# A change to a kernel

A Trainium2 kernel in raw Bass. Each change is traced through the code before it is run; then its result is given, and at the end why.

## The inputs

From the reference program:

~~~python
D_MODEL = 2048
BATCH = 1
SEQ = 512
DEPTH = 1
DEC_BATCH = 8
DEC_SEQ = 8
PAST_LEN = 2048
PAGE_SIZE = 128
N_HEADS = 8
QK_NOPE_DIM = 128
QK_ROPE_DIM = 64
V_HEAD_DIM = 128
Q_RANK = 512
KV_RANK = 256
MLA_WIDTH = N_HEADS * V_HEAD_DIM
MLA_SCALE = (QK_NOPE_DIM + QK_ROPE_DIM) ** -0.5
ROPE_THETA = 10000.0
Q_BLOCK = 128
POOL_GROUPS = 4
POOL_WINDOWS = (2, 4, 8, 16)
POOL_GROUP_DIM = 128
POOL_WIDTH = POOL_GROUPS * POOL_GROUP_DIM
POOL_STATE_LEN = 15
MEM_TOKENS = 256
MEM_HEADS = 4
MEM_HEAD_DIM = 128
MEM_WIDTH = MEM_HEADS * MEM_HEAD_DIM
D_MIX = MLA_WIDTH + POOL_WIDTH + MEM_WIDTH
D_IN = Q_RANK + KV_RANK + QK_ROPE_DIM + POOL_WIDTH + MEM_WIDTH + D_MIX
SPLIT_POINTS = (Q_RANK, Q_RANK + KV_RANK, Q_RANK + KV_RANK + QK_ROPE_DIM,
                Q_RANK + KV_RANK + QK_ROPE_DIM + POOL_WIDTH,
                Q_RANK + KV_RANK + QK_ROPE_DIM + POOL_WIDTH + MEM_WIDTH)
RMS_EPS = 1e-6
kernel_name = "hymba_mla_pool_memory_decode_step"
~~~

The reference program's inputs, by name, type and shape:

~~~text
x_prompt: float32 [1, 512, 2048]
x_sample: float32 [8, 8, 2048]
mem_prompt: float32 [1, 256, 2048]
cache_ckv: float32 [1, 160, 128, 256]
cache_krope: float32 [1, 160, 128, 64]
page_table: int32 [8, 16]
state_pool: float32 [1, 8, 15, 512]
cache_mem_k: float32 [1, 8, 256, 4, 128]
cache_mem_v: float32 [1, 8, 256, 4, 128]
attn_norm: float32 [1, 2048]
mem_norm: float32 [1, 2048]
w_in: float32 [1, 2048, 3904]
q_a_norm: float32 [1, 512]
w_q_b: float32 [1, 512, 8, 192]
kv_a_norm: float32 [1, 256]
w_k_b: float32 [1, 256, 8, 128]
w_v_b: float32 [1, 256, 8, 128]
w_pool: float32 [1, 4, 128, 128]
pool_scale: float32 [1, 512]
w_mem_kv: float32 [1, 2048, 1024]
w_out: float32 [1, 2048, 2048]
final_norm: float32 [2048]
~~~

## The kernel

This version passes the check below. Parts that the changes do not touch are left out, as marked.

~~~python
import math
from contextlib import ExitStack
import numpy as np
import concourse.bass as bass
from concourse import mybir
F32 = mybir.dt.float32
F32R = mybir.dt.float32r
I32 = mybir.dt.int32
ALU = mybir.AluOpType
ACT = mybir.ActivationFunctionType
AX = mybir.AxisListType.X
P = 128
D = 2048
SEQ = 512
DB, DS = 8, 8
NS = DB * DS
T = SEQ + NS
TH = T // 2
# ... lines 19 to 22 left out
NH, NOPE, ROPE, DV = 8, 128, 64, 128
QR, KVR = 512, 256
KV = KVR + ROPE
SCALE = (NOPE + ROPE) ** -0.5
# ... lines 27 to 45 left out
def f32(ap):
    return ap.bitcast(F32)
# ... lines 48 to 57 left out
def unit_width(u):
    return KV * len(kv_rows(u)) if u < KV_UNITS else SLOT
# ... lines 60 to 76 left out
    def sem(self, name):
        one = self.held.enter_context(self.nc.semaphore(name))
        self.used.append(one)
        return one
# ... lines 81 to 94 left out
def load_units(sp, a, s, u0, u1):
    for u in range(u0, u1):
        if u >= RAW:
            sp.wait_ge(s.w_used, u - RAW + 1)
        dst = s.wraw[:, u % RAW, 0:unit_width(u)]
        i, r = divmod(u - KV_UNITS, 3)
        if u < KV_UNITS:
            src = a["w_kv"][u][:, 0:unit_width(u)]
        elif i >= MIXED:
            src = a["w_feat"][u - BASE]
        elif r == 2:
            src = a["w_feat"][i]
        else:
            src = a["w_mem_kv"][P * (2 * i + r):P * (2 * i + r) + P, :]
        sp.dma_start(dst, src).then_inc(s.w_landed[u % RAW], 16)
def hi_slot(s, u):
    n = (u + HI - 1) % HI if u < FIRST else u % SPL
    return s.whi[:, n, :] if n < SPL else s.whx[:]
def hi_free(eng, s, u):
    before = u - (HI if u < FIRST + SPL else SPL)
    if before >= 0:
        eng.wait_ge(s.w_used, before + 1)
def split_hi(act, s, u0, u1, lo=0):
    for u in range(u0, u1):
        act.wait_ge(s.w_landed[u % RAW], 16 * (u // RAW + 1))
        hi_free(act, s, u)
        w = unit_width(u)
        act.activation(hi_slot(s, u)[:, lo:w], s.wraw[:, u % RAW, lo:w], ACT.Copy).then_inc(s.w_hi, 1)
def split_lo(dve, s, u0, u1, lo=0):
    for u in range(u0, u1):
        dve.wait_ge(s.w_hi, u + 1)
        w = unit_width(u)
        dve.tensor_tensor(s.wlo[:, u % RAW, lo:w], s.wraw[:, u % RAW, lo:w], f32(hi_slot(s, u)[:, lo:w]),
                          ALU.subtract).then_inc(s.w_lo, 1)
def wait_split(pe, s, u):
    pe.wait_ge(s.w_hi, u + 1)
    pe.wait_ge(s.w_lo, u + 1)
def split_pair(s, u):
    return hi_slot(s, u), s.wlo[:, u % RAW, :]
X_CHUNKS = ((0, 1), (1, 2), (2, 4), (4, 8), (8, 12), (12, 16))
ROWS = TT + 2
FIRST_X, WARM = 2 * P, 12
ROUND_ROWS = ((2,), (3, 4), (), (5,), (6,), (), (), ())
def leave(eng, s):
    eng.drain().then_inc(s.left, 1)
def enter(eng, s, stages, units):
    eng.wait_ge(s.left, 4 * stages)
    eng.wait_ge(s.w_used, units)
def front_stage(nc, a, s, block):
    with ExitStack() as ctx:
        sem = s.sem
        xraw, xhi, xlo, gx = s.xraw, s.xhi, s.xlo, s.gx
        at = Map(nc, 0)
        memkv, xnat = at("memkv", [P, 2, 2 * MW]), at("x_nat", [P, 2, D])
        gmem, rm = at("g_mem", [P, KD]), at("rm", [P, 16])
        wpr, wph, wpl = at("w_pool_raw", [P, GR, P]), at("w_pool_hi", [P, GR, P], F32R), at("w_pool_lo", [P, GR, P], F32R)
        gkv, cos, sin = at("g_kv", [P, KVR]), at("cos", [P, TT, 32]), at("sin", [P, TT, 32])
        icnt, psc, rx = at("inv_count", [P, GR, UPAD]), at("pool_scale", [P, GR]), at("rx", [P, 8, TT])
        s.whx = at("w_hi_more", [P, SLOT], F32R)
        U = at("u_ext", [P, GR, ULEN])
        mem = at.at
        mraw, mhi = at("mem_raw", [P, KD, MT]), at("mem_hi", [P, KD, MT], F32R)
        mlo = place(nc, mem, "mem_lo", [P, KD, MT], F32R)
        at = Map(nc, mem)
        dhi, dlo = at("diff_hi", [P, T], F32R), at("diff_lo", [P, T], F32R)
        po = at("pool_out", [P, GR, T])
        xs = s.zq_lo[:].rearrange("p k t -> p (k t)")[:, 0:KD * 2 * NS].rearrange("p (k t) -> p k t", k=KD)
        wins = s.qm[:].rearrange("p h t -> p (h t)")
        s0, s1 = wins[:, 0:ULEN], wins[:, ULEN:2 * ULEN]
        us = wins[:, 2 * ULEN:2 * ULEN + GR * NS].rearrange("p (g t) -> p g t", g=GR)
        rbc, gt, th = s.rbc, s.gt, s.th
        wide = gt[:].rearrange("p a t -> p (a t)")
        k4 = ctx.enter_context(nc.psum_tensor("kv_acc", [P, 4, 512], F32))
        z = ctx.enter_context(nc.psum_tensor("z_acc", [P, 2, 2, 512], F32))
        def by_seq(ap):
            return ap[:, UPAD + SEQ:ULEN].rearrange("p (b t) -> p b t", t=UEXT)
        def halves(ap):
            return ap.rearrange("p (a b) -> p a b", a=2)
        xt_landed, memx = [sem(f"p_xt{i}") for i in range(len(X_CHUNKS))], [sem(f"p_memx{i}") for i in range(4)]
        x_hi, m_hi, m_lo, gx_in, gx0_in, kv_raw = sem("p_xhi"), sem("p_mhi"), sem("p_mlo"), sem("p_gmem"), sem("p_gx"), sem("p_kvraw")
        m_chain, m_root, evac, evac_v, ident = sem("p_mchain"), sem("p_mroot"), sem("p_evac"), sem("p_evac_v"), sem("p_ident")
        tab, xn = sem("p_tables"), [sem("p_xn0"), sem("p_xn1")]
        x_lo, sq, chain, root = sem("p_xlo"), sem("p_sq"), sem("p_chain"), sem("p_root")
        kv_z, kv_sq, kv_n, rope, prep = sem("p_kvz"), sem("p_kvsq"), sem("p_kvn"), sem("p_rope"), sem("p_prep")
        diag, bc, bc_out, z_out = sem("p_diag"), sem("p_bc"), sem("p_bc_out"), sem("p_z_out")
        u_ready, win, diff, pooled, pool_out = sem("p_u"), sem("p_win"), sem("p_diff"), sem("p_pooled"), sem("p_pool_out")
        tail, tail_sb, st_in = sem("p_tail"), sem("p_tail_sb"), sem("p_state_in")
        x0_hi, x0_lo = sem("p_x0hi"), sem("p_x0lo")
        w0_in, w0_hi, w0_lo, xs_hi, xs_lo, kv_low = sem("p_w0in"), sem("p_w0hi"), sem("p_w0lo"), sem("p_xshi"), sem("p_xslo"), sem("p_kvlow")
        wp_in, wp_hi, wp_lo, bent, gated, out = sem("p_wp_in"), sem("p_wp_hi"), sem("p_wp_lo"), sem("p_bent"), sem("p_gated"), s.stored[1]
        def rows(i):
            return P if i < TT - 1 else NS
        def kv_bank(i):
            return k4[:, i, 0:KV] if i < 4 else z[:, 1, 0, 0:KV]
        def m_acc(i, j):
            return z[:, i, j, :]
        def zacc(j):
            return z[:, j % 2, :, 0:TH] if j >= GR else k4[:, 2 * (j % 2):2 * (j % 2) + 2, 0:TH]
        def unit_rows(c):
            rows_ = kv_rows(c)
            return slice(rows_[0], rows_[-1] + 1)
        s.front_sums = zacc(FRONT - 1)
        assert FRONT - 1 == QA[-1]
        @block.sync
        def _(sp):
            def x_chunk(c):
                k0, k1 = X_CHUNKS[c]
                sp.dma_start(xraw[:, k0:k1, :], a["xT"][:, k0:k1, :]).then_inc(xt_landed[c], 16)
            def mem_chunk(c):
                sp.dma_start(mraw[:, 4 * c:4 * c + 4, :], a["memT"][:, 4 * c:4 * c + 4, :]).then_inc(memx[c], 16)
            x_chunk(0)
            sp.dma_start(gx[:], a["attn_norm_c"]).then_inc(gx0_in, 16)
            sp.dma_start(s.wraw[:, 0, KV:unit_width(0)], a["w_kv"][0][:, KV:unit_width(0)]).then_inc(s.w_landed[0], 16)
            x_chunk(2)
            load_units(sp, a, s, 1, 2)
            x_chunk(3)
            load_units(sp, a, s, 2, 4)
            x_chunk(4)
            sp.dma_start(gmem[:], a["mem_norm_c"]).then_inc(gx_in, 16)
            x_chunk(5)
            load_units(sp, a, s, 4, 5)
            mem_chunk(0)
            load_units(sp, a, s, 5, feat_unit(0) + 1)
            for i in range(1, MIXED):
                if i in (1, 3, 5):
                    mem_chunk((i + 1) // 2)
                load_units(sp, a, s, mem_unit(2 * i), feat_unit(i) + 1)
                if i == 1:
                    sp.dma_start(s0[:, 0:GR * DB * STATE], a["state_t"]).then_inc(st_in, 16)
                    for dst, src in ((psc[:], a["pool_scale_c"]),
                                     (icnt[:], a["inv_count"]), (cos[:], a["cos_t"]), (sin[:], a["sin_t"]),
                                     (gkv[:], a["kv_a_norm"].to_broadcast([P, KVR]))):
                        sp.dma_start(dst, src).then_inc(tab, 16)
                if i == 2:
                    sp.dma_start(wpr[:], a["w_pool_t"]).then_inc(wp_in, 16)
            load_units(sp, a, s, BASE + MIXED, BASE + MIXED + RAW - 1)
            sp.wait_ge(evac, 2)
            sp.wait_ge(evac_v, 2)
            sp.dma_start(a["o_mk"].rearrange("(i p) c -> p i c", p=P), memkv[:, :, 0:MW]).then_inc(s.stored[0], 16)
            sp.dma_start(a["o_mv"].rearrange("(i p) c -> p i c", p=P), memkv[:, :, MW:2 * MW]).then_inc(s.stored[0], 16)
            sp.wait_ge(kv_n, TT)
            sp.wait_ge(rope, 6)
            for dst, src in (
                    (a["o_ckv_p"].rearrange("(i p) c -> p i c", p=P), s.kvn[:, 0:4, 0:KVR]),
                    (a["o_kr_p"].rearrange("(i p) c -> p i c", p=P), s.kvn[:, 0:4, KVR:KV]),
                    (a["o_ckv_s"], s.kvn[0:NS, 4, 0:KVR]), (a["o_kr_s"], s.kvn[0:NS, 4, KVR:KV]),
                    (a["o_pool_s"][:, 0:STATE - DS, :], a["state_pool"][:, DS:STATE, :])):
                sp.dma_start(dst, src).then_inc(out, 16)
            load_units(sp, a, s, BASE + MIXED + RAW - 1, BASE + 18)
            sp.wait_ge(tail_sb, 2)
            sp.dma_start(a["o_pool_p"], xnat[0:STATE, 0, 0:GR * P]).then_inc(out, 16)
            for b in range(DB):
                sp.dma_start(a["o_pool_s"][b, STATE - DS:STATE, :],
                             xnat[DS * b:DS * b + DS, 1, 0:GR * P]).then_inc(out, 16)
            for g in range(GR):
                load_units(sp, a, s, BASE + 18 + 2 * g, BASE + 20 + 2 * g)
                sp.wait_ge(gated, 2 * g + 2)
                sp.dma_start(s.spill[GATE_TILE[g]], gt[:, g % GT, :]).then_inc(s.spilled[g % GT], 16)
            sp.wait_ge(out, 16 * (6 + DB))
            sp.wait_ge(s.stored[0], 32)
            leave(sp, s)
        @block.gpsimd
        def _(pool):
            pool.memset(s.ident[:], 0.0).then_inc(ident, 1)
            pool.memset(s.ones[:], 1.0).then_inc(ident, 1)
            pool.memset(rx[:], 1.0).then_inc(prep, 1)
            pool.memset(s.kvn[:, 4, :], 0.0).then_inc(prep, 1)
            pool.wait_ge(ident, 2)
            pool.affine_select(out=s.ident[:], in_=s.ident[:], compare_op=ALU.not_equal, fill=1.0,
                               base=0, pattern=[[-1, P]], channel_multiplier=1).then_inc(ident, 1)
            pool.wait_ge(st_in, 16)
            pool.memset(U[:, :, 0:UPAD], 0.0).then_inc(prep, 1)
            for g in range(GR):
                src = s0[:, DB * STATE * g:DB * STATE * (g + 1)].rearrange("p (b t) -> p b t", t=STATE)
                pool.tensor_copy(by_seq(U[:, g, :])[:, :, 0:STATE], src).then_inc(prep, 1)
            pool.wait_ge(kv_z, TT)
            pool.wait_ge(tab, 16 * 5)
            k1, k2 = s.kvn[:, :, KVR:KVR + 32], s.kvn[:, :, KVR + 32:KV]
            t = [wide[:, 640 + 160 * j:800 + 160 * j].rearrange("p (i c) -> p i c", i=TT) for j in range(4)]
            pool.tensor_tensor(t[0], k1, cos[:], ALU.mult).then_inc(rope, 1)
            pool.tensor_tensor(t[1], k2, sin[:], ALU.mult).then_inc(rope, 1)
            pool.tensor_tensor(t[2], k1, sin[:], ALU.mult).then_inc(rope, 1)
            pool.tensor_tensor(t[3], k2, cos[:], ALU.mult).then_inc(rope, 1)
            pool.wait_ge(rope, 4)
            pool.tensor_tensor(k1, t[0], t[1], ALU.subtract).then_inc(rope, 1)
            pool.tensor_tensor(k2, t[2], t[3], ALU.add).then_inc(rope, 1)
            n = 0
            for g in range(GR):
                pool.wait_ge(u_ready, 4 * (g + 1))
                if g == 0:
                    pool.wait_ge(prep, 3 + GR)
                else:
                    pool.wait_ge(diff, g)
                cur, nxt, other = U[:, g, :], s0, s1
                lo = 0
                for level in range(g + 1):
                    sh = 1 << level
                    lo += sh
                    pool.tensor_tensor(nxt[:, lo:ULEN], cur[:, lo:ULEN], cur[:, lo - sh:ULEN - sh],
                                       ALU.add).then_inc(win, 1)
                    n += 1
                    pool.wait_ge(win, n)
                    cur, nxt, other = nxt, other, nxt
            for g, j in enumerate(PGATE):
                pool.wait_ge(bent, g + 1)
                pool.wait_ge(pool_out, g + 1)
                v = gt[:, g % GT, :]
                pool.tensor_tensor(po[:, g, :], po[:, g, :], v, ALU.mult).then_inc(gated, 1)
                pool.wait_ge(gated, 2 * g + 1)
                pool.tensor_tensor(v, po[:, g, :], th[:], ALU.mult).then_inc(gated, 1)
            pool.wait_ge(gated, 2 * GR)
            leave(pool, s)
        @block.scalar
        def _(act):
            def row_source(r):
                return a["x"][P * r:P * r + rows(r), :] if r < TT else a["mem"][P * (r - TT):P * (r - TT) + P, :]
            def row_count(r):
                return rows(r) if r < TT else P
            def load_row(r):
                act.dma_start(xnat[0:row_count(r), r % 2, :], row_source(r)).then_inc(xn[r % 2], 16)
            def square_row(r):
                m = row_count(r)
                act.wait_ge(xn[r % 2], 16 * (r // 2 + 1))
                e = xnat[0:m, r % 2, :]
                total = rx[0:m, 0, r:r + 1] if r < TT else rm[0:m, r - TT:r - TT + 1]
                act.activation(e, e, ACT.Square, accum_out=total).then_inc(sq, 1)
                act.wait_ge(sq, r + 1)
                if r + 2 < ROWS:
                    load_row(r + 2)
            def memory_hi(k):
                act.wait_ge(memx[k // 4], 16)
                act.activation(mhi[:, k, :], mraw[:, k, :], ACT.Identity, scale=gmem[:, k:k + 1]).then_inc(m_hi, 1)
                split_hi(act, s, mem_unit(k), mem_unit(k) + 1)
            act.dma_start(s.wraw[:, 0, 0:KV], a["w_kv"][0][:, 0:KV]).then_inc(w0_in, 16)
            k0, k1 = X_CHUNKS[1]
            act.dma_start(xraw[:, k0:k1, :], a["xT"][:, k0:k1, :]).then_inc(xt_landed[1], 16)
            act.wait_ge(prep, 1)
            act.activation(rx[:, 2, :], rx[:, 0, :], ACT.Sqrt).then_inc(root, 1)
            act.wait_ge(w0_in, 16)
            act.activation(hi_slot(s, 0)[:, 0:KV], s.wraw[:, 0, 0:KV], ACT.Copy).then_inc(w0_hi, 1)
            act.wait_ge(gx0_in, 16)
            for c, (k0, k1) in enumerate(X_CHUNKS):
                if c == 1:
                    act.wait_ge(s.w_landed[0], 16)
                    act.activation(hi_slot(s, 0)[:, KV:2 * KV], s.wraw[:, 0, KV:2 * KV], ACT.Copy).then_inc(w0_hi, 1)
                act.wait_ge(xt_landed[c], 16)
                for k in range(k0, k1):
# ... lines 342 to 348 stand in the diff
                    if k == 1:
                        split_hi(act, s, 0, 1, 2 * KV)
                    if k in (12, 13):
                        load_row(k - 12)
                    if k % KV_K == KV_K - 1 or k == KD - 1:
                        act.wait_ge(x_hi, k + 1)
                        part = unit_rows(k // KV_K)
                        act.activation(xs[:, part, 0:NS], f32(xhi[:, part, SEQ:T]), ACT.Copy).then_inc(xs_hi, 1)
                    if k == 15:
                        square_row(0)
            act.wait_ge(gx_in, 16)
            for i in range(MIXED):
                memory_hi(2 * i)
                if i == 0:
                    square_row(1)
                if i == 2:
                    act.wait_ge(chain, 1)
                    act.activation(rx[:, 2, :], rx[:, 1, :], ACT.Sqrt).then_inc(root, 1)
                memory_hi(2 * i + 1)
                if i == 3:
                    for r in range(TT):
                        act.wait_ge(kv_z, r + 1)
                        n = rows(r)
                        act.activation(th[0:n, 0:KVR], s.kvn[0:n, r, 0:KVR], ACT.Square,
                                       accum_out=rx[0:n, 4, r:r + 1]).then_inc(kv_sq, 1)
                        act.wait_ge(kv_sq, r + 1)
                if i == 0:
                    act.wait_ge(s.w_used, KV_UNITS)
                    act.activation(th[0:NS, 0:KV], kv_bank(4)[NS:2 * NS], ACT.Copy).then_inc(kv_low, 1)
                split_hi(act, s, feat_unit(i), feat_unit(i) + 1)
                for r in ROUND_ROWS[i]:
                    square_row(r)
                if i == 5:
                    act.wait_ge(m_chain, 1)
                    act.activation(rm[:, 4:6], rm[:, 2:4], ACT.Sqrt).then_inc(m_root, 1)
                if i == 4:
                    act.wait_ge(chain, 1 + 5 + 1)
                    act.activation(rx[:, 6, :], rx[:, 5, :], ACT.Sqrt).then_inc(root, 1)
                if i == 4:
                    act.wait_ge(wp_in, 16)
                    act.activation(wph[:], wpr[:], ACT.Copy).then_inc(wp_hi, 1)
            act.wait_ge(s.w_used, mem_unit(KD - 1) + 1)
            act.wait_ge(m_chain, 6)
            for i in range(2):
                act.activation(memkv[:, i, MW:2 * MW], m_acc(i, 1), ACT.Copy, scale=rm[:, 8 + i:9 + i]).then_inc(evac_v, 1)
            for j in range(GR - 1, FRONT):
                u = BASE + 2 * j + 2
                split_hi(act, s, u, u + 2)
                if j == 7:
                    act.wait_ge(tail, 1)
                    act.activation(xnat[0:STATE, 0, 0:GR * P], k4[0:STATE, 2, :], ACT.Copy).then_inc(tail_sb, 1)
                    act.activation(xnat[0:NS, 1, 0:GR * P], k4[0:NS, 3, :], ACT.Copy).then_inc(tail_sb, 1)
                if j in PGATE:
                    g = j - PGATE[0]
                    act.wait_ge(z_out, z_evacs(j + 1))
                    if g:
                        act.wait_ge(gated, 2 * g)
                    act.activation(th[:], gt[:, g % GT, :], ACT.Sigmoid).then_inc(bent, 1)
            act.wait_ge(bent, GR)
            leave(act, s)
        @block.vector
        def _(dve):
            n = [0]
            def link(ins):
                n[0] += 1
                ins.then_inc(chain, 1)
                dve.wait_ge(chain, n[0])
            l = [0]
            def m_link(ins):
# ... lines 418 to 425 stand in the diff
                    dve.tensor_tensor(s.wlo[:, 0, KV:2 * KV], s.wraw[:, 0, KV:2 * KV], f32(hi_slot(s, 0)[:, KV:2 * KV]),
                                      ALU.subtract).then_inc(w0_lo, 1)
                elif k == 2:
                    split_lo(dve, s, 0, 1, 2 * KV)
                elif k and k % KV_K == 0:
                    split_lo(dve, s, k // KV_K, k // KV_K + 1)
                parts = ((slice(0, FIRST_X), x0_hi, x0_lo), (slice(FIRST_X, T), x_hi, x_lo)) if k < 2 else ((slice(0, T), x_hi, x_lo),)
                for cols, hi_done, lo_done in parts:
# ... lines 434 to 439 stand in the diff
                    dve.tensor_copy(xs[:, part, NS:2 * NS], f32(xlo[:, part, SEQ:T])).then_inc(xs_lo, 1)
            def memory(k):
                dve.wait_ge(m_hi, k + 1)
                dve.scalar_tensor_tensor(out=mlo[:, k, :], in0=mraw[:, k, :], scalar=gmem[:, k:k + 1],
                                         in1=f32(mhi[:, k, :]), op0=ALU.mult, op1=ALU.subtract).then_inc(m_lo, 1)
                split_lo(dve, s, mem_unit(k), mem_unit(k) + 1)
            def u_evac(g):
                dve.wait_ge(s.w_used, feat_unit(2 * g + 1) + 1)
                acc = zacc(g)
                if g == 0:
                    dve.wait_ge(prep, 3 + GR)
                dve.tensor_tensor(U[:, g, UPAD:UPAD + TH], acc[:, 0, :], rbc[:, 0, :], ALU.mult).then_inc(u_ready, 1)
                dve.tensor_tensor(U[:, g, UPAD + TH:UPAD + SEQ], acc[:, 1, 0:SEQ - TH], rbc[:, 1, 0:SEQ - TH],
                                  ALU.mult).then_inc(u_ready, 1)
                dve.tensor_tensor(by_seq(U[:, g, :])[:, :, STATE:UEXT],
                                  acc[:, 1, SEQ - TH:TH].rearrange("p (b t) -> p b t", t=DS),
                                  rbc[:, 1, SEQ - TH:TH].rearrange("p (b t) -> p b t", t=DS), ALU.mult).then_inc(u_ready, 1)
                dve.tensor_tensor(us[:, g, :], acc[:, 1, SEQ - TH:TH], rbc[:, 1, SEQ - TH:TH], ALU.mult).then_inc(u_ready, 1)
            for i in range(MIXED):
                memory(2 * i)
                if i == 2:
                    dve.wait_ge(root, 2)
                    rsqrt(dve, link, rx[:, 1, :], rx[:, 2, :], rx[:, 7, :], rx[:, 3, :])
                    dve.wait_ge(ident, 3)
                    for r in range(TT):
                        dve.tensor_scalar(wide[:, P * r:P * r + P], s.ident[:], rx[:, 3, r:r + 1], None, ALU.mult).then_inc(diag, 1)
                memory(2 * i + 1)
                if i == 0:
                    dve.wait_ge(prep, 2)
                    dve.wait_ge(s.w_used, KV_UNITS)
                    dve.wait_ge(kv_low, 1)
                    dve.tensor_tensor(s.kvn[0:NS, 4, :], kv_bank(4)[0:NS], th[0:NS, 0:KV], ALU.add).then_inc(kv_raw, 1)
                    for r in range(4):
                        dve.tensor_copy(s.kvn[:, r, :], kv_bank(r)).then_inc(kv_raw, 1)
                if i == 2:
                    split_lo(dve, s, feat_unit(i), feat_unit(i) + 1)
                    dve.wait_ge(bc, 1)
                    dve.tensor_copy(rbc[:].rearrange("p a b -> p (a b)"), k4[:, 2:4, :].rearrange("p a b -> p (a b)")[:, 0:T]).then_inc(bc_out, 1)
                    dve.wait_ge(bc_out, 1)
                if i and i % 2 == 0:
                    u_evac(i // 2 - 1)
                if i == 2:
                    dve.wait_ge(kv_raw, TT)
                    for r in range(TT):
                        m = rows(r)
                        dve.tensor_scalar(s.kvn[0:m, r, :], s.kvn[0:m, r, :], rx[0:m, 3, r:r + 1], None, ALU.mult).then_inc(kv_z, 1)
                else:
                    split_lo(dve, s, feat_unit(i), feat_unit(i) + 1)
                if i == 1:
                    dve.wait_ge(sq, TT)
                    link(dve.tensor_scalar(rx[:, 1, :], rx[:, 0, :], 1.0 / D, EPS, ALU.mult, ALU.add))
                if i == 4:
                    dve.wait_ge(sq, ROWS)
                    m_link(dve.tensor_scalar(rm[:, 2:4], rm[:, 0:2], 1.0 / D, EPS, ALU.mult, ALU.add))
                if i == 3:
                    dve.wait_ge(kv_sq, TT)
                    link(dve.tensor_scalar(rx[:, 5, :], rx[:, 4, :], 1.0 / KVR, EPS, ALU.mult, ALU.add))
                if i == 5:
                    dve.wait_ge(m_root, 1)
                    rsqrt(dve, m_link, rm[:, 2:4], rm[:, 4:6], rm[:, 6:8], rm[:, 8:10])
                if i == 4:
                    dve.wait_ge(root, 3)
                    rsqrt(dve, link, rx[:, 5, :], rx[:, 6, :], rx[:, 7, :], rx[:, 4, :])
                    dve.wait_ge(tab, 16 * 5)
                    for r in range(TT):
                        dve.scalar_tensor_tensor(out=s.kvn[:, r, 0:KVR], in0=s.kvn[:, r, 0:KVR], scalar=rx[:, 4, r:r + 1],
                                                 in1=gkv[:], op0=ALU.mult, op1=ALU.mult).then_inc(kv_n, 1)
                if i == 4:
                    dve.wait_ge(wp_hi, 1)
                    dve.tensor_tensor(wpl[:], wpr[:], f32(wph[:]), ALU.subtract).then_inc(wp_lo, 1)
            dve.wait_ge(s.w_used, mem_unit(KD - 1) + 1)
            for i in range(2):
                dve.tensor_scalar(memkv[:, i, 0:MW], m_acc(i, 0), rm[:, 8 + i:9 + i], None, ALU.mult).then_inc(evac, 1)
            for j in range(GR - 1, FRONT):
                g = j - UU[0] - 5
                if 0 <= g < GR:
                    dve.wait_ge(pooled, g + 1)
                    dve.tensor_scalar(halves(po[:, g, :]), k4[:, 0:2, 0:TH], psc[:, g:g + 1], None, ALU.mult).then_inc(pool_out, 1)
                u = BASE + 2 * j + 2
                split_lo(dve, s, u, u + 2)
# ... lines 520 to 535 left out
                if 0 <= g < GR:
# ... lines 537 to 545 left out
                    link(dve.scalar_tensor_tensor(out=wide[:, SEQ:T].rearrange("p (b t) -> p b t", t=DS),
# ... lines 547 to 550 left out
                    link(dve.tensor_copy(dhi[:], wide[:, 0:T]))
                    dve.tensor_tensor(dlo[:], wide[:, 0:T], f32(dhi[:]), ALU.subtract).then_inc(diff, 1)
            leave(dve, s)
        @block.tensor
        def _(pe):
            def latents(u):
                w = [[v[:, KV * kk:KV * kk + KV] for v in split_pair(s, u)] for kk in range(KV_K)]
                for kk, k in enumerate(kv_rows(u)):
                    if k < 2:
                        pe.wait_ge(w0_hi, k + 1)
                        pe.wait_ge(w0_lo, k + 1)
                    else:
                        wait_split(pe, s, u)
                    if k < 2:
                        pe.wait_ge(x0_lo, k + 1)
                    else:
                        pe.wait_ge(x_lo, k + 1)
                    for i in range(4):
                        if k < 2 and P * i == FIRST_X:
                            pe.wait_ge(x_lo, k + 1)
                        product(pe, kv_bank(i), (xhi[:, k, P * i:P * i + P], xlo[:, k, P * i:P * i + P]), w[kk], k == 0, k == KD - 1)
# ... lines 572 to 589 left out
            def half(p):
# ... lines 591 to 594 left out
                for kk in range(8):
                    k = 8 * (p % 2) + kk
                    wk = [v[:, P * kk:P * kk + P] for v in w]
                    for th_ in range(2):
                        last = product(pe, acc[:, th_, :], wk,
                                       (xhi[:, k, TH * th_:TH * th_ + TH], xlo[:, k, TH * th_:TH * th_ + TH]),
# ... lines 601 to 669 left out
DENSE = 4 * (2 * TH + GT * T + T + RAW * SLOT + SPL * SLOT + KD * T + KD)
# ... lines 671 to 677 left out
def middle_stage(nc, a, s, block):
    with ExitStack() as ctx:
        sem = s.sem
        xhi, xlo, rbc, gt, th = s.xhi, s.xlo, s.rbc, s.gt, s.th
# ... lines 682 to 700 left out
        tails = s.zq[:, :, SEQ:T]
# ... lines 702 to 704 left out
        sq, v, root, r = at("zq_sq", [P, 4, T]), at("qv", [P, T]), at("qroot", [P, T]), at("qr", [P, T])
# ... lines 706 to 727 left out
        new, old = slice(SEQ, T), slice(0, SEQ)
# ... lines 729 to 753 left out
        def own(n):
            return slice(NS * (n % 2), NS * (n % 2) + NS)
# ... lines 756 to 852 left out
        def _(act):
# ... lines 854 to 882 left out
            def exps(b):
                m, e = main(b), sc[own(b), b % 2, 0:NS]
                act.activation(m, m, ACT.Exp, bias=st[:, b % 2, 1:2], scale=SCALE, accum_out=st[:, b % 2, 2:3]).then_inc(exped, 1)
                act.activation(e, e, ACT.Exp, bias=st[own(b), b % 2, 1:2], scale=SCALE,
# ... lines 887 to 973 left out
        def _(dve):
# ... lines 975 to 1083 left out
            for n_ in range(STEPS):
# ... lines 1085 to 1089 left out
                if n_ < QUADS:
# ... lines 1091 to 1094 left out
                    dve.tensor_tensor_reduce(out=main(b, 512 * c, 512 * c + 512)[at], in0=p_s[0:NS, n_ % 2, :],
                                             in1=low[0:NS, :], scale=1.0, scalar=-3.0e38, op0=ALU.add, op1=ALU.max,
# ... lines 1097 to 1106 left out
                if q == 0 and b < DB:
                    dve.wait_ge(tail_out, 1)
                    at = own(b)
                    dve.tensor_tensor_reduce(out=sc[at, b % 2, 0:NS], in0=tails[at, b // 2, :], in1=msk[at, NS - DS - DS * b:2 * NS - DS - DS * b],
                                             scale=1.0, scalar=-3.0e38, op0=ALU.add, op1=ALU.max,
# ... lines 1112 to 1158 left out
        def _(pe):
            def fill(p0, p1):
                for p in range(p0, p1):
# ... lines 1162 to 1169 left out
                    for kk in range(8):
                        k = kk + 8 * second
                        last = product(pe, z[:, (2 * j + hf) % 3, 0:TH], [x[:, P * kk:P * kk + P] for x in w],
                                       (xhi[:, k, TH * hf:TH * hf + TH], xlo[:, k, TH * hf:TH * hf + TH]), k == 0, k == KD - 1)
# ... lines 1174 to 1180 left out
            pe.transpose(p_s[0:ROPE, 0, 2 * NS:3 * NS], s.kvn[0:NS, 4, KVR:KV], s.ident[0:NS, 0:NS]).then_inc(kt_ps, 1)
# ... lines 1182 to 1190 left out
            for k in range(4):
                for c in range(2):
                    last = pe.matmul(p_o[NS * c:NS * c + NS, :], s.zq[:, k, SEQ:T], wqn[:, k, 512 * c:512 * c + 512],
# ... lines 1194 to 1335 left out
class Tiles:
# ... lines 1337 to 1343 left out
    def __init__(self, nc, mix):
# ... lines 1345 to 1352 left out
        self.raw = [[room[:, 3072:4096] if o is None else at(o, f"o_raw{c}{i}", [P, 1024], F32)[:] for i, o in enumerate(offs)]
# ... lines 1354 to 1388 left out
def attention_stage(nc, a, s, block):
    with ExitStack() as ctx:
        sem = s.sem
# ... lines 1392 to 1492 left out
        def group_rows(b):
            return slice(GROWS * b, GROWS * b + GROWS)
# ... lines 1495 to 1543 left out
        def _(sp):
# ... lines 1545 to 1599 left out
            for n in range(2):
                sp.dma_start(yt.ys[:, n, :, :], x_sample(a["x"][SEQ:T, :], n)).then_inc(xs_in, 16)
# ... lines 1602 to 1656 left out
        def _(act):
# ... lines 1658 to 1667 left out
            def rope_high(i):
                rows = slice(P * i, P * i + P)
# ... lines 1670 to 1683 left out
            def exps(h, i):
                act.wait_ge(nmax, 4 * h + i + 1)
                act.activation(p_rows(h, i), p_rows(h, i), ACT.Exp, bias=st[:, h % 2, 0, i:i + 1], scale=-1.0,
                               accum_out=st[:, h % 2, 1, i:i + 1]).then_inc(exped, 1)
            def divide(h, i):
                act.wait_ge(inv, h + 1)
                act.activation(p_rows(h, i), p_rows(h, i), ACT.Copy, scale=st[:, h % 2, 2, i:i + 1]).then_inc(scaled, 1)
# ... lines 1691 to 1705 left out
            def m_exps(n):
# ... lines 1707 to 1711 left out
                for i in range(4):
                    act.activation(m_probs(n)[:, i, :], m_scores(n, i), ACT.Exp, bias=mst[:, n % 2, 1, i:i + 1], scale=MSCALE,
# ... lines 1714 to 1725 left out
            def g_exps():
                act.wait_ge(g_nm, 1)
                for g in range(2):
                    act.activation(gp[:, g, :], both(p_g)[:, g, :], ACT.Exp, bias=gst[:, 1, g:g + 1], scale=MSCALE,
# ... lines 1730 to 1754 left out
            def sample_high(k):
# ... lines 1756 to 1762 left out
                act.activation(yt.ms[:, k, 0:NS], s.mix[:, k, SEQ:T], ACT.Copy).then_inc(y_shi, 1)
# ... lines 1764 to 1945 left out
            for n, l in ((0, 0), (0, 1), (1, 0)):
                for i in (0, 1):
                    v = tile_block(i, n, l)
                    act.activation(v, v, ACT.Copy, scale=yt.st[:, 7, COL[i]:COL[i] + 1]).then_inc(y_right, 1)
# ... lines 1950 to 1952 left out
            def half_root(n, row):
                col = slice(COL[2 + n], COL[2 + n] + 1)
                act.activation(yt.st[:, 5, col], yt.st[:, row, col], ACT.Sqrt, bias=yt.st[:, 4, col], scale=0.25 / D).then_inc(root, 1)
            def scale_right(n):
                act.wait_ge(y_inv, 2 + n)
                for l in range(2):
                    v = tile_block(2 + n, 0, l)
                    act.activation(v, v, ACT.Copy, scale=yt.st[:, 7, COL[2 + n]:COL[2 + n] + 1]).then_inc(y_right, 1)
# ... lines 1961 to 1978 left out
        def _(dve):
# ... lines 1980 to 1989 left out
            def sample_low(k):
                dve.wait_ge(y_shi, k + 1)
                dve.tensor_tensor(yt.ms[:, k, NS:2 * NS], s.mix[:, k, SEQ:T], f32(yt.ms[:, k, 0:NS]), ALU.subtract).then_inc(y_slo, 1)
            def mix_sum(n):
                m, c = SUMS[n]
                here, there = slice(4 * c, 4 * c + 4), slice(KH + 4 * c, KH + 4 * c + 4)
# ... lines 1996 to 2099 left out
            def rope_low(i):
                rows = slice(P * i, P * i + P)
# ... lines 2102 to 2110 left out
            def maxima(h, i):
# ... lines 2112 to 2115 left out
                dve.tensor_tensor_reduce(out=p_rows(h, i), in0=sc_rows(i, n), in1=msk[:, SEQ - n:SEQ],
                                         scale=-SCALE, scalar=3.0e38, op0=ALU.add, op1=ALU.min,
# ... lines 2118 to 2121 left out
            def turned(h, u):
                o = slice(PT_AT[u], PT_AT[u + 1])
# ... lines 2124 to 2179 left out
            dve.tensor_tensor(s.qm[:, MH - 1, TH:T], s.middle_sums, s.rbc[:, 1, :], ALU.mult).then_inc(qm_out, 1)
# ... lines 2181 to 2209 left out
            for h in range(LASTH):
                for i in range(4):
                    maxima(h, i)
                if h == 0:
                    dve.wait_ge(s.mix_in, 64)
                    mixs = s.mix[:, 0:NH, SEQ:T]
# ... lines 2216 to 2374 left out
            cols, halves = [slice(COL[i], COL[i] + 1) for i in (2, 3)], [slice(256 * c, 256 * c + 256) for c in range(2)]
# ... lines 2376 to 2418 left out
        def _(pe):
# ... lines 2420 to 2470 left out
            def scores(h, i):
                n = max(P * (i + 1), 2 * P)
                rows = slice(P * i, P * i + P)
# ... lines 2474 to 2517 left out
            def m_score(n):
# ... lines 2519 to 2524 left out
                for i in range(4):
                    rows = slice(P * i, P * i + P)
# ... lines 2527 to 2614 left out
            def y_tile(u, t, cols=slice(0, 512), bank=None):
                n, m, kp = out_unit(u)
                hi_, lo_ = split_slot(u)
                begins, rows = m not in (Q6, Q7, Q3), slice(P * t, P * t + P)
                for kk in range(2):
# ... lines 2620 to 2626 left out
                    last = product(pe, (BANK[m] if bank is None else bank)[:, t, cols], (v[0][:, rows], v[1][:, rows]), w, begins and k == 0, k == KH - 1, not begins)
# ... lines 2628 to 2646 left out
            for i in range(4):
                last = pe.transpose(p_s[0:ROPE, 2, P * i:P * i + P], s.kvn[:, i, KVR:KV], s.ident[:])
# ... lines 2649 to 2794 left out
            for c in range(2):
                for u in range(unit_of(1, Q4, 0), OUT_UNITS):
                    last = y_tile(u, 1, slice(256 * c, 256 * c + 256), (ybank, zbank)[c])
                last.then_inc(tile_done, 1)
def build(nc, a):
    with ExitStack() as ctx:
        sb = lambda n, sh, dt=F32: ctx.enter_context(nc.sbuf_tensor(n, sh, dt))
        s = Shared(nc)
        sem = s.sem
# ... lines 2804 to 2811 left out
        s.spill = nc.dram_tensor("gate_spill", [KD, P, T], F32, kind="Internal").ap()
        s.ident, s.ones = sb("ident", [P, P]), sb("ones", [P, P])
        s.xraw, s.xlo = place(nc, 0, "x_raw", [P, KD, T]), place(nc, 0, "x_lo", [P, KD, T], F32R)
        s.mix = sb("mix", [P, KD, T])
        block = ctx.enter_context(nc.Block())
        with ExitStack() as mid:
            mb = lambda n, sh, dt=F32: mid.enter_context(nc.sbuf_tensor(n, sh, dt))
            s.tiles = Tiles(nc, s.mix)
            s.zq_lo = place(nc, 0, "zq_lo", [P, 4, T], F32R)
            s.zq = mb("zq", [P, 4, T])
            s.qm_lo = place(nc, 0, "qm_lo", [P, MH, T], F32R)
            s.qm = mb("qm", [P, MH, T])
            s.memkv, s.memkv_lo = place(nc, 0, "memkv_again", [P, 2, 2 * MW]), place(nc, 0, "memkv_low", [P, 2, 2 * MW], F32R)
            s.od = place(nc, 16 * MW, "o_diag", [P, MW])
            s.kvn = mb("kvn", [P, TT, KV])
            s.olt = mb("o_lat_t", [P, 2, NH, DB, DS])
            with ExitStack() as dense:
                fb = lambda n, sh, dt=F32: dense.enter_context(nc.sbuf_tensor(n, sh, dt))
                s.rbc, s.gt, s.th = fb("rstd_bc", [P, 2, TH]), fb("gate_tmp", [P, GT, T]), fb("gate_act", [P, T])
                s.wraw = place(nc, 0, "w_raw", [P, RAW, SLOT])
                s.wlo = fb("w_lo", [P, RAW, SLOT], F32R)
                s.whi = fb("w_hi", [P, SPL, SLOT], F32R)
                s.xhi, s.gx = fb("x_hi", [P, KD, T], F32R), fb("g_x", [P, KD])
# ... lines 2835 to 2863 left out
def laid_out(x_prompt, x_sample, mem_prompt, cache_ckv, cache_krope, page_table, state_pool, cache_mem_k, cache_mem_v,
# ... lines 2865 to 2869 left out
    col = lambda v: c(v.reshape(-1, P).T)
    w_kv = np.zeros((KV_UNITS * KV_K * P, KV), np.float32)
    w_kv[:D] = w[:, QR:QR + KV]
    w_kv = w_kv.reshape(KV_UNITS, KV_K, P, KV).transpose(0, 2, 1, 3).reshape(KV_UNITS, P, KV_K * KV)
    o = QR + KV
    feats = [None] * FEATS
    for start, which in ((0, QA), (o, UU), (o + MW, QM)):
# ... lines 2877 to 2882 left out
    pos = np.concatenate([np.arange(SEQ), np.tile(PAST + np.arange(DS), DB), np.zeros(TT * P - T)]).astype(np.float32)
# ... lines 2884 to 2886 left out
    return {
        "x": x, "xT": c(x.T.reshape(KD, P, T).transpose(1, 0, 2)),
        "mem": mem_prompt.reshape(MT, D), "memT": c(mem_prompt.reshape(MT, D).T.reshape(KD, P, MT).transpose(1, 0, 2)),
# ... lines 2890 to 2918 left out
~~~

## The check

Each version is built for the chip and then run in the instruction-level simulator with its race detector on. The run must end, and the outputs must be finite and agree with the reference within bounds. A version can fail by a data race, a semaphore race, a deadlock, NaN or inf, wrong values, a read of memory that it has not written, or a refusal by the build. The simulator fills memory that was never written with NaN and refuses most reads of bytes that still belong to an earlier tile.

## Change 1, to the kernel above

~~~diff
--- before.py
+++ after.py
@@ -342,7 +342,8 @@
                     if k > 1 and k % KV_K == 0:
                         split_hi(act, s, k // KV_K, k // KV_K + 1)
                     if k < 2:
-                        act.activation(xhi[:, k, 0:FIRST_X], xraw[:, k, 0:FIRST_X], ACT.Identity, scale=gx[:, k:k + 1]).then_inc(x0_hi, 1)
+                        if k:
+                            act.activation(xhi[:, k, 0:FIRST_X], xraw[:, k, 0:FIRST_X], ACT.Identity, scale=gx[:, k:k + 1]).then_inc(x0_hi, 1)
                         act.activation(xhi[:, k, FIRST_X:T], xraw[:, k, FIRST_X:T], ACT.Identity, scale=gx[:, k:k + 1]).then_inc(x_hi, 1)
                     else:
                         act.activation(xhi[:, k, :], xraw[:, k, :], ACT.Identity, scale=gx[:, k:k + 1]).then_inc(x_hi, 1)
@@ -418,8 +419,9 @@
                 l[0] += 1
                 ins.then_inc(m_chain, 1)
                 dve.wait_ge(m_chain, l[0])
-            dve.wait_ge(w0_hi, 1)
-            dve.tensor_tensor(s.wlo[:, 0, 0:KV], s.wraw[:, 0, 0:KV], f32(hi_slot(s, 0)[:, 0:KV]), ALU.subtract).then_inc(w0_lo, 1)
+            dve.wait_ge(gx0_in, 16)
+            dve.wait_ge(xt_landed[0], 16)
+            dve.tensor_scalar(xhi[:, 0, 0:FIRST_X], xraw[:, 0, 0:FIRST_X], gx[:, 0:1], None, ALU.mult).then_inc(x0_hi, 1)
             for k in range(KD):
                 if k == 1:
                     dve.wait_ge(w0_hi, 2)
@@ -434,6 +436,9 @@
                     dve.wait_ge(hi_done, k + 1)
                     dve.scalar_tensor_tensor(out=xlo[:, k, cols], in0=xraw[:, k, cols], scalar=gx[:, k:k + 1],
                                              in1=f32(xhi[:, k, cols]), op0=ALU.mult, op1=ALU.subtract).then_inc(lo_done, 1)
+                    if k == 0 and lo_done is x0_lo:
+                        dve.wait_ge(w0_hi, 1)
+                        dve.tensor_tensor(s.wlo[:, 0, 0:KV], s.wraw[:, 0, 0:KV], f32(hi_slot(s, 0)[:, 0:KV]), ALU.subtract).then_inc(w0_lo, 1)
                 if k % KV_K == KV_K - 1 or k == KD - 1:
                     dve.wait_ge(x_lo, k + 1)
                     part = unit_rows(k // KV_K)
~~~

### Trace

1. Inventory.
 - Hunk 1 (scalar queue): for `k < 2` the activation into `xhi[:, k, 0:FIRST_X]` with `x0_hi` +1 now runs only for k = 1. The activation for columns 256:576 with `x_hi` stays.
 - Hunk 2 (vector queue, before the k loop): the `wlo[:, 0, 0:KV]` subtract and its `w0_hi` wait leave. In come waits on `gx0_in` and `xt_landed[0]`, plus a `tensor_scalar` writing `xhi[:, 0, 0:256]` with `x0_hi` +1.
 - Hunk 3: the `w0_hi` wait and the `wlo` subtract (`w0_lo` +1) return after the k = 0 first-part `xlo` write.

2. Operands of the new instruction. `tensor_scalar(xhi[:, 0, 0:FIRST_X], xraw[:, 0, 0:FIRST_X], gx[:, 0:1], None, ALU.mult)` has one SBUF tensor input and a [128,1] fp32 pointer scalar, all starting at partition 0. The Vector engine takes a per-partition scalar operand, as the Trainium skill's VectorE page states. The output is F32R, a dtype the vector queue already writes in `dve.tensor_copy(dhi[:], ...)`. The later `xlo` subtracts whatever high part was stored, so hi + lo still rebuilds the product. Legal, and numerically sound.

3. Are the inputs there? `xraw[:, 0:1, :]` comes from `x_chunk(0)`, which adds 16 to `xt_landed[0]`; `gx` comes from the transfer adding 16 to `gx0_in`. Both are waited on in full, each semaphore having only that one transfer. The reads are covered.

4. Does the moved `wlo` subtract still reach its readers in order? On k = 0, `parts` has two entries; the first has `lo_done is x0_lo`, so the block runs once, with `w0_hi` at 1 or more. `w0_lo` goes to 1 there and to 2 at k = 1, after `wait_ge(w0_hi, 2)`. `latents` waits `w0_lo` at k + 1 and `x0_lo` at k + 1. Counts 1 and 2 keep their meaning, all from the vector queue.

5. Can the move deadlock? The scalar queue's path to its first `w0_hi` increment waits on `prep` 1 and `w0_in` 16, neither of them fed by the vector queue. The vector queue waits on `x0_hi` 1, which its own earlier instruction supplies. No cycle appears.

6. Now the count on `x0_hi`. Before, both increments came from the scalar queue, k = 0 then k = 1, so value 1 meant k = 0 was done. After the change there are two producers:
 - the vector queue, once, for k = 0;
 - the scalar queue, once, for k = 1, through `if k:`.
 The waits are `dve.wait_ge(hi_done, k + 1)`: 1 for k = 0 and 2 for k = 1. The wait for 2 needs both increments and is unambiguous. The question is whether the wait for 1 can be met by the scalar increment.

7. What holds the scalar increment back? Its queue goes: `w0_in` DMA, `xt_landed[1]` DMA, `prep` 1, the `Sqrt` on `rx`, `w0_in` 16, the `w0_hi` first copy, `gx0_in` 16, `xt_landed[0]` 16, `xhi[:, 0, 256:576]`, `w_landed[0]` 16, the `w0_hi` second copy, `xt_landed[1]` 16, `xhi[:, 1, 0:256]`. These waits are fed by DMA queues and the pool's memset. The `x_hi` wait and `xs` copy at `k % KV_K == KV_K - 1` depend on the scalar queue's own work. None needs `x0_hi`, `x0_lo`, `w0_lo` or anything else from the vector queue.

8. Does the vector queue's program order close it? The wait stands behind the `tensor_scalar`, but issue is not completion: the Trainium skill says the DRAIN emitted after every DVE op does not make a same-engine read-after-write safe, so a wait or an explicit drain is needed between these two. The semaphore here is the ambiguous one. If the vector multiply is late, the scalar k = 1 activation raises `x0_hi` to 1, the wait passes, and `scalar_tensor_tensor` reads `xhi[:, 0, 0:256]` without knowing the multiply has landed.

9. Is that likely in time? The multiply can start when chunk 0 and `gx` land, while the scalar queue still has two activations and a chunk to pass. On an ordinary schedule the right increment comes first, so wrong values need not show. The order is by timing alone, though, and a detector that checks ordering sees two unordered increments able to satisfy one wait. The underlying read-after-write on `xhi` is a consequence of the same gap.

10. Remaining places. `xs` copies read only columns SEQ:T of `xhi`, outside 0:256. The scalar queue's remaining write for k = 0 covers 256:576, disjoint from the vector write. The left-out lines 572 to 589 and 601 to 669 are not visible; they could not order the scalar k = 1 activation after the vector multiply.

11. Forecast: the one fault found is `x0_hi` fed from two queues with a wait for 1 that either increment can meet. It should be reported as a semaphore race, ahead of the possible data race on `xhi[:, 0, 0:256]` that follows from it.

Verdict before the run: it fails with a semaphore race (chance of passing: 8 in 100).

### Result

The version failed with a semaphore race.

~~~text
SemaphoreRace: Activation (I-283) increments semaphore 166:p_x0hi from 1 to 2 and is not ordered after DVE (I-568)'s wait for it >= 1, which can be met by DVE (I-566) (incremented it to 1) and also by this update: on hardware the wait may pass after either.
~~~

## Trying a fix

Steps 6 to 8 found this fault: Activation I-283 is the k = 1 increment of p_x0hi, DVE I-566 the new multiply, DVE I-568 the wait for 1. The repair can order I-283 after I-566; a wait in the scalar queue does so without another semaphore.

~~~diff
--- before.py
+++ after.py
@@ -344,4 +344,5 @@
                     if k < 2:
                         if k:
+                            act.wait_ge(x0_hi, 1)
                             act.activation(xhi[:, k, 0:FIRST_X], xraw[:, k, 0:FIRST_X], ACT.Identity, scale=gx[:, k:k + 1]).then_inc(x0_hi, 1)
                         act.activation(xhi[:, k, FIRST_X:T], xraw[:, k, FIRST_X:T], ACT.Identity, scale=gx[:, k:k + 1]).then_inc(x_hi, 1)
~~~

Only the vector multiply can satisfy the scalar wait for 1, so the k = 1 increment follows the increment that the vector wait counted. The total stays 2. The multiply waits only for `gx0_in` and `xt_landed[0]`, so no cycle forms. A fault hidden behind this race remains possible, such as a reader in a left-out line, but the printed tensor waits already reach the multiply through `x0_lo`. Chance of passing: 93 in 100.

The patched version passed the check.

The pass confirms that the added `act.wait_ge(x0_hi, 1)` ends the semaphore race in the check and brings neither deadlock nor another reported fault; the patched version was not run on a chip. It cures the fault and keeps all three hunks. It gives up an overlap: the scalar queue's k = 1 activation, and what stands behind it, now waits for the vector multiply. No hunk was tested alone.

## Why change 1 failed

The deciding rule is a settled point of the semaphore check: an increment that a wait for at least a count did not count is safe when ordered after that wait, or after the increments that it counted. Before the change, the scalar queue made both increments, k = 0 before k = 1, so a count of 1 meant k = 0. After it, the scalar queue's k = 1 increment is ordered neither after the vector wait for 1 nor after the multiply's increment, which that wait counted.

A chip could be harmed: a wait met by the wrong increment would let `scalar_tensor_tensor` read stale `xhi`.

The trace in hindsight. The forecast was right, and by the true cause. Step 6 decided it by listing the two producers of `x0_hi` against the wait for 1; step 7 followed the scalar path and found no wait on the vector queue. Step 9's expectation that the vector increment comes first in ordinary timing agrees with the message, where Activation takes the count from 1 to 2. The possible read-after-write race on `xhi[:, 0, 0:256]` in steps 8 and 11 has the same root. The patched version closes it too, because only the multiply can raise `x0_hi` to 1. Its pass also supports steps 2 to 5, on operands, inputs, the moved `wlo` subtract and deadlock, for the simulator. Step 10 named left-out lines, but the verdict did not rest on them.

To carry over. When one of several increments of a counted semaphore moves to another engine, check for each wait below the total that every increment it does not count is ordered after the wait, or after the increments that it counts. That the counted increment stands in front of the wait in its own queue does not order an increment from another queue.
